# A change to a kernel

A Trainium2 kernel in Tile for eight cores. Each change is traced through the code before it is run; then its result is given, and at the end why.

## The inputs

From the reference program:

~~~python
D_MODEL = 1024
BATCH = 1
SEQ = 512
DEPTH = 2
N_MIXERS = 2
N_S5_LAYERS = (DEPTH + 1) // 2
N_ATTN_LAYERS = DEPTH // 2
S5_GROUP = 16
S5_GROUPS = D_MODEL // S5_GROUP
S5_STATE = 64
S5_DT_MIN = 1e-3
S5_DT_MAX = 1e-1
S5_EIG_CLIP = -1e-4
ATTN_HEAD_DIM = 64
ATTN_HEADS = D_MODEL // (2 * ATTN_HEAD_DIM)
Q_BLOCK = 128
REL_BUCKETS = 32
REL_MAX_DIST = 128
D_FF = 2816
CONV_WIDTH = 3
NORM_EPS = 1e-6
SUBLN_EPS = 1e-5
kernel_name = "hybrid_s5_diffattn_convffn_encoder"
~~~

The reference program's inputs, by name, type and shape, before any split over the cores:

~~~text
x: bfloat16 [1, 512, 1024]
rel_bias: bfloat16 [32, 8]
norm_mix_g: bfloat16 [2, 1024]
norm_ffn_g: bfloat16 [2, 1024]
final_norm_g: bfloat16 [1024]
s5_lambda_re: bfloat16 [1, 2, 64, 64]
s5_lambda_im: bfloat16 [1, 2, 64, 64]
s5_log_step: bfloat16 [1, 2, 64]
s5_b_re: bfloat16 [1, 2, 64, 64, 16]
s5_b_im: bfloat16 [1, 2, 64, 64, 16]
s5_c_re: bfloat16 [1, 2, 64, 16, 64]
s5_c_im: bfloat16 [1, 2, 64, 16, 64]
s5_d: bfloat16 [1, 1024]
s5_glu_w: bfloat16 [1, 1024, 1024]
s5_glu_b: bfloat16 [1, 1024]
attn_w_qkv: bfloat16 [1, 1024, 3072]
attn_lambda_q1: bfloat16 [1, 64]
attn_lambda_k1: bfloat16 [1, 64]
attn_lambda_q2: bfloat16 [1, 64]
attn_lambda_k2: bfloat16 [1, 64]
attn_subln_g: bfloat16 [1, 128]
attn_w_o: bfloat16 [1, 1024, 1024]
ffn_w_up: bfloat16 [2, 1024, 5632]
ffn_conv_w: bfloat16 [2, 3, 5632]
ffn_conv_b: bfloat16 [2, 5632]
ffn_w_down: bfloat16 [2, 2816, 1024]
~~~

## The kernel

This version passes the check below. Parts that the changes do not touch are left out, as marked.

~~~python
import math
import ml_dtypes
import numpy as np
import concourse.bass as bass
from concourse import mybir
BF = mybir.dt.bfloat16
F32 = mybir.dt.float32
A = mybir.AluOpType
AF = mybir.ActivationFunctionType
GROUPS = [list(range(8))]
ALL8 = ("core_a", "core_b", "hbm")
MAGIC = 12582912.0
TWO_PI = 2.0 * math.pi * (1.0 - 2.0**-22)
LAMBDA_INIT = 0.8 - 0.6 * math.exp(-0.3)
KT = [(0, 128), (128, 128), (256, 96)]
def input_shard_spec():
    return {
        "rel_bias": (None, ALL8),
        "s5_lambda_re": (None, None, ALL8, None),
        "s5_lambda_im": (None, None, ALL8, None),
        "s5_log_step": (None, None, ALL8),
        "s5_b_re": (None, None, ALL8, None, None),
# ... lines 23 to 28 left out
def _consts():
    bf = ml_dtypes.bfloat16
    ident = np.eye(128, dtype=np.float32)
    anti = ident[::-1].copy()
    sw = np.zeros((128, 128), np.float32)
# ... lines 34 to 36 left out
    cb = np.concatenate([ident, sw, anti, np.full((128, 128), 1.0 / 1024, np.float32), np.ones((128, 64), np.float32)], 1)
# ... lines 38 to 40 left out
    bucket = np.where(delta > 0, 16, 0) + np.where(n < 8, n, large)
    onehot = (np.arange(32)[:, None] == bucket[None, :]).astype(np.float32)
    f = np.zeros((128, 2 + 16 * 8 + 9 + 16 * 64), np.float32)
    f[:64, 0] = -1.0
    f[64:, 0] = 1.0
    f[:, 1] = -f[:, 0]
    eb = np.zeros((2, 8, 8), np.float32)
    eb[0] = 7 - np.arange(8)
    eb[1] = np.arange(8)
    f[:, 2:130] = eb.reshape(1, -1)
    f[:, 130:139] = np.arange(9)[None]
    ek = np.zeros((2, 8, 64), np.float32)
    ek[0] = np.arange(64)
    ek[1] = 63 - np.arange(64)
    f[:, 139:] = ek.reshape(1, -1)
    return cb.astype(bf), onehot.astype(bf), f
def kernel(tc, ins, outs):
    nc = tc.nc
    v, act, pe, pool, sp = nc.vector, nc.scalar, nc.tensor, nc.gpsimd, nc.sync
    out = outs[0]
    pid = nc.partition_id()
    cb_np, onehot_np, cf_np = _consts()
    cb_d = nc.inline_tensor(cb_np, name="cb_const")
    oh_d = nc.inline_tensor(onehot_np, name="oh_const")
    cf_d = nc.inline_tensor(cf_np, name="cf_const")
    bvec_d = nc.dram_tensor("bvec_scratch", [1, 1024], BF)
    with tc.sbuf_pool(name="sb", bufs=1) as sb, tc.psum_pool(name="ps", bufs=8) as pp:
        cur = [sb]
        def T(shape, dt, name, keep=False):
            return (sb if keep else cur[0]).tile(shape, dt, name=name)
        def PS():
            return pp.tile([128, 512], F32, name="ps", tag="ps")
        def after(ins, *others):
            for o in others:
                tc.add_manual_dep(
                    ins.ins, o.ins.name, mybir.DependencyInfo(mybir.DependencyClass.Sync, mybir.DependencyReason.DATA), reason="pace"
                )
            return ins
        s5_pool = tc.sbuf_pool(name="s5", bufs=1)
        cur[0] = s5_pool.__enter__()
        cb = T([128, 576], BF, "cb", keep=True)
        cf = T([128, 139 + 1024], F32, "cf")
        ident, sw, anti, ones_n, ones1 = cb[:, 0:128], cb[:, 128:256], cb[:, 256:384], cb[:, 384:512], cb[:, 512:576]
        sgn_n, sgn_p = cf[:, 0:1], cf[:, 1:2]
        praw = T([32, 2, 64], BF, "praw")
        lstep = T([128, 16], BF, "lstep")
        sp.dma_start(out=cb[:], in_=cb_d[:, :])
        for r, nm in ((0, "s5_lambda_re"), (16, "s5_lambda_im")):
            for h in range(2):
                sp.dma_start(out=praw[r : r + 16, h, :], in_=ins[nm][:, :, :, :].rearrange("a d g p -> (a d g) p"))
        sp.dma_start(out=lstep[:], in_=ins["s5_log_step"][:, :, :].rearrange("a d g -> (a d g)").partition_broadcast(128))
        sp.dma_start(out=cf[:], in_=cf_d[:, :])
        xf = T([128, 4, 1024], BF, "xf")
        xv = ins["x"][:, :, :].rearrange("b (k h j) c -> (b h) k j c", h=2, j=4)
        bx = T([128, 16, 16], BF, "bx")
        by = T([128, 16, 16], BF, "by")
        for t, lo, hi in ((bx, "s5_b_re", "s5_b_im"), (by, "s5_b_im", "s5_b_re")):
            for s, nm in ((0, lo), (64, hi)):
                act.dma_start(out=t[s : s + 64, :, :], in_=ins[nm][:, :, :, :, :].rearrange("a d g p c -> p (a d g) c"))
        for j in range(4):
            for h in range(2):
                sp.dma_start(out=xf[64 * h : 64 * h + 64, j, :], in_=xv[h][:, j, :])
        craw = T([128, 2, 2, 128], BF, "craw")
        for q, (lo, hi) in enumerate((("s5_c_re", "s5_c_im"), ("s5_c_im", "s5_c_re"))):
            for s, nm in ((0, lo), (64, hi)):
                act.dma_start(
                    out=craw[:, q, :, s : s + 64], in_=ins[nm][:, :, :, :, :].rearrange("a d g c p -> (g c) (a d) p")
                )
        xl = T([128, 4, 128], BF, "xl")
        for h in range(2):
            sp.dma_start(out=xl[64 * h : 64 * h + 64, :, :], in_=xv[h][:, :, bass.ds(pid * 128, 128)])
        gbc = T([128, 128], BF, "gbc")
        sp.dma_start(out=gbc[:], in_=ins["norm_mix_g"][0:1, bass.ds(pid * 128, 128)].rearrange("a c -> (a c)").partition_broadcast(128))
        dsk = T([16, 8], BF, "dsk")
        sp.dma_start(out=dsk[:], in_=ins["s5_d"][:, :].rearrange("a (g c) -> c (a g)", c=16))
        xrow = T([64, 1024], BF, "xrow", keep=True)
        sp.dma_start(out=xrow[:], in_=ins["x"][0, bass.ds(pid * 64, 64), :])
        vraw = T([48, 128], BF, "vraw", keep=True)
        for i, ap in enumerate(
            (ins["norm_ffn_g"][0], ins["norm_mix_g"][1], ins["norm_ffn_g"][1], ins["final_norm_g"][:], ins["s5_glu_b"][0])
        ):
            sp.dma_start(out=vraw[8 * i : 8 * i + 8, :], in_=ap.rearrange("(r c) -> r c", c=128))
        sp.dma_start(out=vraw[40:41, :], in_=ins["attn_subln_g"][:, :])
        brow = T([1, 1024], BF, "brow", keep=True)
        sp.dma_start(out=brow[:], in_=ins["s5_glu_b"][:, :])
        glw = [T([128, 4, 1024], BF, f"glw{i}", keep=True) for i in range(2)]
        for i in range(2):
            sp.dma_start(out=glw[i][:], in_=ins["s5_glu_w"][0, 512 * i : 512 * i + 512, :].rearrange("(t p) c -> p t c", p=128))
        cvraw = T([16, 352], BF, "cvraw", keep=True)
        for s in range(2):
            col = bass.ds(pid * 352 + s * 2816, 352)
            sp.dma_start(out=cvraw[6 * s : 6 * s + 6, :], in_=ins["ffn_conv_w"][:, :, col].rearrange("l k c -> (l k) c"))
            sp.dma_start(out=cvraw[12 + 2 * s : 14 + 2 * s, :], in_=ins["ffn_conv_b"][:, col])
        wup = [[T([128, 8, 352], BF, f"wup{l}{s}", keep=True) for s in range(2)] for l in range(2)]
        wdn = [T([128, 3, 1024], BF, f"wdn{l}", keep=True) for l in range(2)]
        wqkv = T([128, 8, 3, 128], BF, "wqkv", keep=True)
        wo = [T([128, 4, 1024], BF, f"wo{i}", keep=True) for i in range(2)]
        def load_up(l, *deps):
            for s in range(2):
                after(
                    sp.dma_start(
                        out=wup[l][s][:],
                        in_=ins["ffn_w_up"][l, :, bass.ds(pid * 352 + s * 2816, 352)].rearrange("(t p) c -> p t c", p=128),
                    ),
                    *deps,
                )
        def load_down(l, *deps):
            for k, (o, n) in enumerate(KT):
                after(sp.dma_start(out=wdn[l][0:n, k, :], in_=ins["ffn_w_down"][l, o : o + n, :]), *deps)
        load_up(0)
        relb = T([32, 1], BF, "relb", keep=True)
        oh = T([32, 1024], BF, "oh", keep=True)
        sp.dma_start(out=relb[:], in_=ins["rel_bias"][:, :])
        sp.dma_start(out=oh[:], in_=oh_d[:, :])
        lq = T([128, 4, 64], BF, "lq", keep=True)
        for i, nm in enumerate(("attn_lambda_q1", "attn_lambda_k1", "attn_lambda_q2", "attn_lambda_k2")):
            sp.dma_start(out=lq[:, i, :], in_=ins[nm][0].partition_broadcast(128))
        epsn = T([128, 1], F32, "epsn", keep=True)
        v.memset(epsn[:], 1e-6)
        epss = T([128, 1], F32, "epss", keep=True)
        v.memset(epss[:], 1e-5)
        pst = PS()
        pe.matmul(pst[:, 0:32], praw[:].rearrange("r h p -> r (h p)"), ident[0:32, 0:32], start=True, stop=True)
        lre = T([128, 16], F32, "lre")
        lim = T([128, 16], F32, "lim")
        v.tensor_scalar(lre[:], pst[:, 0:16], -1e-4, None, A.min)
        v.tensor_copy(lim[:], pst[:, 16:32])
        step = T([128, 16], F32, "step")
        act.activation(step[:], lstep[:], AF.Exp)
        sl = T([128, 16], F32, "sl")
        v.tensor_tensor(sl[:], step[:], lre[:], A.mult)
        tau = T([128, 16], F32, "tau")
        v.scalar_tensor_tensor(tau[:], lim[:], 1.0 / (2.0 * math.pi), step[:], A.mult, A.mult)
        def frac(dst, src, tmp):
            v.tensor_scalar(tmp, src, MAGIC, MAGIC, A.add, A.subtract)
            v.tensor_tensor(dst, src, tmp, A.subtract)
        tmp16 = T([128, 16], F32, "tmp16")
        frac(tau[:], tau[:], tmp16[:])
        NE = 17
        def be(ap, n):
            return ap.unsqueeze(2).broadcast_to([128, 16, n])
        eB = cf[:, 2:130].rearrange("p (d e) -> p d e", d=16)
        eC = cf[:, 130:139].unsqueeze(1).broadcast_to([128, 16, 9])
        marg = T([128, 16, NE], F32, "marg")
        v.tensor_tensor(marg[:, :, 0:8], be(sl[:], 8), eB, A.mult)
        v.tensor_tensor(marg[:, :, 8:17], be(sl[:], 9), eC, A.mult)
        mag = T([128, 16, NE], F32, "mag")
        act.activation(mag[:], marg[:], AF.Exp)
        targ = T([128, 2, 16, NE], F32, "targ")
        v.tensor_tensor(targ[:, 1, :, 0:8], be(tau[:], 8), eB, A.mult)
        v.tensor_tensor(targ[:, 1, :, 8:17], be(tau[:], 9), eC, A.mult)
        v.tensor_scalar(targ[:, 0], targ[:, 1], 0.25, None, A.add)
        ttmp = T([128, 2, 16, NE], F32, "ttmp")
        frac(targ[:], targ[:], ttmp[:])
        trig = T([128, 2, 16, NE], F32, "trig")
        act.activation(trig[:], targ[:], AF.Sin, scale=TWO_PI)
        ap_ = T([128, 2, 16, NE], F32, "apow")
        v.tensor_tensor(ap_[:], trig[:], mag[:].unsqueeze(1).broadcast_to([128, 2, 16, NE]), A.mult)
        den = T([128, 16], F32, "den")
        t1 = T([128, 16], F32, "t1_")
# ... lines 201 to 210 left out
        nr = T([128, 16], F32, "nr")
        v.tensor_scalar(nr[:], ap_[:, 0, :, 9], -1.0, None, A.add)
        ni = ap_[:, 1, :, 9]
        fr = T([128, 16], F32, "fr")
        fi = T([128, 16], F32, "fi")
        v.tensor_tensor(fr[:], nr[:], lrd[:], A.mult)
        v.tensor_tensor(t1[:], ni, lid[:], A.mult)
        v.tensor_tensor(fr[:], fr[:], t1[:], A.add)
        v.tensor_tensor(fi[:], ni, lrd[:], A.mult)
        v.tensor_tensor(t2[:], nr[:], lid[:], A.mult)
        v.tensor_tensor(fi[:], fi[:], t2[:], A.subtract)
        wre = T([128, 16, 8], F32, "wre")
        wim = T([128, 16, 8], F32, "wim")
        wt = T([128, 16, 8], F32, "wt")
        are, aim = ap_[:, 0, :, 0:8], ap_[:, 1, :, 0:8]
        v.tensor_tensor(wre[:], are, be(fr[:], 8), A.mult)
        v.tensor_tensor(wt[:], aim, be(fi[:], 8), A.mult)
        v.tensor_tensor(wre[:], wre[:], wt[:], A.subtract)
        v.tensor_tensor(wim[:], are, be(fi[:], 8), A.mult)
        wt2 = T([128, 16, 8], F32, "wt2")
        v.tensor_tensor(wt2[:], aim, be(fr[:], 8), A.mult)
        v.tensor_tensor(wim[:], wim[:], wt2[:], A.add)
        v.tensor_scalar(wim[:], wim[:], sgn_n, None, A.mult)
        bpa = T([128, 16, 8, 16], BF, "bpa")
        bpb = T([128, 16, 8, 16], BF, "bpb")
        def bc4(w_, n):
            return w_.unsqueeze(3).broadcast_to([128, 16, n, 16])
        def bb4(b_, n):
            return b_.unsqueeze(2).broadcast_to([128, 16, n, 16])
        pool.tensor_tensor(bpb[:], bc4(wim[:], 8), bb4(by[:], 8), A.mult)
        v.tensor_tensor(bpa[:], bc4(wre[:], 8), bb4(bx[:], 8), A.mult)
        pc = PS()
        for q in range(2):
            for d in range(2):
                o = (q * 2 + d) * 128
                pe.matmul(pc[:, o : o + 128], craw[:, q, d, :], ident, start=True, stop=True)
        cxy = T([128, 2, 16, 16], BF, "cxy")
        act.activation(cxy[:].rearrange("p q d c -> p (q d c)"), pc[:], AF.Copy)
        car = T([128, 16, 9], F32, "car")
        cai = T([128, 16, 9], F32, "cai")
        v.tensor_scalar(car[:], ap_[:, 0, :, 8:17], sgn_p, None, A.mult)
        v.tensor_scalar(cai[:], ap_[:, 1, :, 8:17], -1.0, None, A.mult)
        cpa = T([128, 16, 9, 16], BF, "cpa")
        cpb = T([128, 16, 9, 16], BF, "cpb")
        pool.tensor_tensor(cpb[:], bc4(cai[:], 9), bb4(cxy[:, 1], 9), A.mult)
        v.tensor_tensor(cpa[:], bc4(car[:], 9), bb4(cxy[:, 0], 9), A.mult)
        cp = T([128, 16, 9, 16], BF, "cp")
        v.tensor_tensor(cp[:], cpa[:], cpb[:], A.add)
        tau8 = T([128, 16], F32, "tau8")
        v.tensor_scalar(tau8[:], tau[:], 8.0, None, A.mult)
        frac(tau8[:], tau8[:], tmp16[:])
        rarg = T([128, 2, 16, 64], F32, "rarg")
        rtmp = T([128, 2, 16, 64], F32, "rtmp")
        eK = cf[:, 139:].rearrange("p (d k) -> p d k", d=16)
        v.tensor_tensor(rarg[:, 1], be(tau8[:], 64), eK, A.mult)
        v.tensor_scalar(rarg[:, 0], rarg[:, 1], 0.25, None, A.add)
        frac(rarg[:], rarg[:], rtmp[:])
        rot = T([128, 2, 16, 64], F32, "rot")
        act.activation(rot[:], rarg[:], AF.Sin, scale=TWO_PI)
        mm = T([128, 16, 64], F32, "mm")
        pool.tensor_copy(mm[:], be(mag[:, :, 16], 64))
        pool.memset(mm[:, 0:8, 0], 0.0)
        pool.memset(mm[:, 8:16, 63], 0.0)
        lhsb = T([128, 16, 256], BF, "lhsb")
        for dg in range(0, 16, 2):
            pt = PS()
            for e in range(2):
                o = pt[:, 256 * e : 256 * e + 256]
                pe.matmul(o, bpa[:, dg + e].rearrange("p e c -> p (e c)"), cb[:, 0:256], start=True, stop=False)
                pe.matmul(o, bpb[:, dg + e].rearrange("p e c -> p (e c)"), cb[:, 0:256], start=False, stop=True)
            act.activation(lhsb[:, dg : dg + 2, :].rearrange("p a b -> p (a b)"), pt[:], AF.Copy)
        bb0 = T([128, 16, 16], BF, "bb0")
        v.tensor_tensor(bb0[:, 0:8], bpa[:, 0:8, 7], bpb[:, 0:8, 7], A.add)
# ... lines 284 to 309 left out
        for i in range(8):
            act.dma_start(
                out=toep[16 * i : 16 * i + 16, :, :], in_=fl[:, :, 7 - i : 15 - i, :].rearrange("p g e c -> p g (e c)")
            )
        ssq = T([128, 4], F32, "ssq")
        junk = T([128, 1024], BF, "junk")
        junk2 = T([128, 1024], BF, "junk2")
        for j in range(4):
            if j % 2 == 0:
                act.activation(junk[:], xf[:, j, :], AF.Square, accum_out=ssq[:, j : j + 1])
            else:
                v.scalar_tensor_tensor(junk2[:], xf[:, j, :], 1.0, xf[:, j, :], A.mult, A.mult, accum_out=ssq[:, j : j + 1])
        rx = T([128, 4], F32, "rx")
        rxl = T([128, 4], F32, "rxl")
        act.activation(rxl[:], ssq[:], AF.Ln, bias=epsn[:], scale=1.0 / 1024)
        act.activation(rx[:], rxl[:], AF.Exp, scale=-0.5)
        xn = T([128, 8, 4, 16], BF, "xn")
        for j in range(4):
            v.scalar_tensor_tensor(
                xn[:, :, j, :],
                xl[:, j, :].rearrange("p (g c) -> p g c", g=8),
                rx[:, j : j + 1],
                gbc[:].rearrange("p (g c) -> p g c", g=8),
                A.mult,
                A.mult,
            )
        pu = PS()
        for g in range(8):
            for h in range(2):
                r = slice(64 * h, 64 * h + 64)
                pe.matmul(pu[r, 64 * g : 64 * g + 64], xn[r, g, :, :].rearrange("p j c -> p (j c)"), cb[r, 64 * h : 64 * h + 64], start=True, stop=True)
        u = T([128, 8, 64], BF, "u")
        v.tensor_copy(u[:].rearrange("p g k -> p (g k)"), pu[:])
        xs = T([128, 16, 64], BF, "xs")
        pool.memset(xs[:, 0:8, 0], 0.0)
        pool.memset(xs[:, 8:16, 63], 0.0)
        for d in range(2):
            p1, p2 = PS(), PS()
            for g in range(8):
                pe.matmul(p1[:, 64 * g : 64 * g + 64], lhsb[:, d * 8 + g, 0:128], u[:, g, :], start=True, stop=True)
            for g in range(8):
                pe.matmul(p2[:, 64 * g : 64 * g + 64], lhsb[:, d * 8 + g, 128:256], u[:, g, :], start=True, stop=True)
            cos = rot[:, 0, 8 * d : 8 * d + 8, :].rearrange("p g k -> p (g k)")
            sin = rot[:, 1, 8 * d : 8 * d + 8, :].rearrange("p g k -> p (g k)")
            mmd = mm[:, 8 * d : 8 * d + 8, :].rearrange("p g k -> p (g k)")
            q1 = T([128, 512], F32, f"q1{d}")
            q2 = T([128, 512], F32, f"q2{d}")
            zb = T([128, 512], BF, f"zb{d}")
            v.tensor_tensor(q1[:], p1[:], cos, A.mult)
            v.tensor_tensor(q2[:], p2[:], sin, A.mult)
            v.tensor_tensor(q1[:], q1[:], q2[:], A.add)
            if d == 0:
                v.tensor_tensor_scan(zb[:], mmd, q1[:], 0.0, A.mult, A.add)
            else:
                v.tensor_tensor_scan(zb[:][:, ::-1], mmd[:, ::-1], q1[:][:, ::-1], 0.0, A.mult, A.add)
            pz = PS()
            pe.matmul(pz[:], sw, zb[:], start=True, stop=True)
            q3 = T([128, 8, 64], BF, f"q3{d}")
            q4 = T([128, 8, 64], BF, f"q4{d}")
            v.tensor_tensor(q3[:].rearrange("p g k -> p (g k)"), zb[:], cos, A.mult)
            v.tensor_tensor(q4[:].rearrange("p g k -> p (g k)"), pz[:], sin, A.mult)
            if d == 0:
                v.tensor_tensor(xs[:, 0:8, 1:64], q3[:, :, 0:63], q4[:, :, 0:63], A.subtract)
            else:
                v.tensor_tensor(xs[:, 8:16, 0:63], q3[:, :, 1:64], q4[:, :, 1:64], A.subtract)
# ... lines 375 to 395 left out
        vec = T([128, 41], F32, "vec")
        v.tensor_copy(vec[:], pv[:, 0:41])
        sub_g = T([128, 1], F32, "sub_g")
        v.tensor_scalar(sub_g[:], vec[:, 40:41], 1.0 - LAMBDA_INIT, None, A.mult)
# ... lines 400 to 409 left out
        act.activation(xt_[:].rearrange("p a b -> p (a b)"), px[:], AF.Copy)
        def exchange(items):
            with tc.collective(replica_groups=GROUPS, shared_outs=[o for o, _, _ in items], sems=len(items)) as cc:
                for (o, i, kw), s in zip(items, cc.sems):
                    inc = cc.remote_dma_broadcast_einops(o, i, remote_sem=s, **kw)
                    cc.wait_inc(s, inc, acquire=[o])
        def gather_norm(hres, gcol, tag):
# ... lines 417 to 428 left out
            act.activation(rl[:], pn[:, 0:64], AF.Ln, bias=epsn[:])
            act.activation(rs[:], rl[:], AF.Exp, scale=-0.5)
# ... lines 431 to 457 left out
        load_down(0, glu_first)
        def rank_sum(res, drecv, tag):
            hn = T([128, 8, 64], F32, f"h{tag}")
            for q in range(4):
                pr = PS()
                for r in range(8):
                    pe.matmul(
                        pr[:, 0:128], ident, drecv[q][:, r, :, :].rearrange("p a t -> p (a t)"), start=(r == 0), stop=(r == 7)
                    )
                c = slice(2 * q, 2 * q + 2)
                v.tensor_tensor(hn[:, c, :], pr[:, 0:128].rearrange("p (a t) -> p a t", a=2), res[:, c, :], A.add)
            return hn
        def ffn(l, hin, ra, on_first=None):
            tag = f"f{l}"
            first = None
# ... lines 473 to 515 left out
        hin, ra = gather_norm(h1, 0, "a")
        def more(first):
            for i in range(3):
                after(
# ... lines 520 to 538 left out
        sp.dma_start(out=bvec_d[:, :], in_=bvec[:])
        mst = T([128, 896], BF, "mst")
        bsrc = bvec_d[0:1, 0:896]
        sp.dma_start(out=mst[:], in_=bass.AP(bsrc.tensor, bsrc.offset, [[1, 128], [1, 896]]))
# ... lines 543 to 584 left out
        for i in range(4):
# ... lines 586 to 621 left out
            ol = T([128, 1], F32, f"ol{i}")
            orr = T([128, 1], F32, f"or{i}")
            act.activation(ol[:], os_[:], AF.Ln, bias=epss[:], scale=1.0 / 128)
            act.activation(orr[:], ol[:], AF.Exp, scale=-0.5)
# ... lines 626 to 655 left out
        pn = PS()
# ... lines 657 to 665 left out
        fl_ = T([64, 1], F32, "fl_")
        frs = T([64, 1], F32, "frs")
        act.activation(fl_[:], pn[0:64, 0:1], AF.Ln, bias=epsn[0:64])
        act.activation(frs[:], fl_[:], AF.Exp, scale=-0.5)
# ... lines 670 to 675 left out
        sp.dma_start(out=ov, in_=oall[:].rearrange("p r a c -> p r (a c)"))
        late_pool.__exit__(None, None, None)
~~~

## The check

Each version is built for the chip and then run in the instruction-level simulator with its race detector on. The run must end, and the outputs must be finite and agree with the reference within bounds. A version can fail by a data race, a semaphore race, a deadlock, NaN or inf, wrong values, a read of memory that it has not written, or a refusal by the build. The simulator fills memory that was never written with NaN and refuses most reads of bytes that still belong to an earlier tile. Tile gives a tile its slot at its first write; tiles of one tag take their slots in the order in which the code first writes them, while other ready work may be reordered; a deadlock over slots is found when the kernel is built.

## Change 1, to the kernel above

~~~diff
--- before.py
+++ after.py
@@ -40,19 +40,14 @@
     large = 8 + sum((n >= t).astype(np.int64) for t in (12, 16, 23, 32, 46, 64, 91))
     bucket = np.where(delta > 0, 16, 0) + np.where(n < 8, n, large)
     onehot = (np.arange(32)[:, None] == bucket[None, :]).astype(np.float32)
-    f = np.zeros((128, 2 + 16 * 8 + 9 + 16 * 64), np.float32)
-    f[:64, 0] = -1.0
-    f[64:, 0] = 1.0
-    f[:, 1] = -f[:, 0]
-    eb = np.zeros((2, 8, 8), np.float32)
-    eb[0] = 7 - np.arange(8)
-    eb[1] = np.arange(8)
-    f[:, 2:130] = eb.reshape(1, -1)
-    f[:, 130:139] = np.arange(9)[None]
-    ek = np.zeros((2, 8, 64), np.float32)
-    ek[0] = np.arange(64)
-    ek[1] = 63 - np.arange(64)
-    f[:, 139:] = ek.reshape(1, -1)
+    f = np.zeros((128, 155), np.float32)
+    f[:64, 0] = 1.0
+    f[64:, 0] = -1.0
+    f[:, 2:10] = 7 - np.arange(8)
+    f[:, 10:18] = np.arange(8)
+    f[:, 18:27] = np.arange(9)
+    f[:, 27:91] = np.arange(64)
+    f[:, 91:155] = 63 - np.arange(64)
     return cb.astype(bf), onehot.astype(bf), f
 def kernel(tc, ins, outs):
     nc = tc.nc
@@ -79,42 +74,41 @@
         s5_pool = tc.sbuf_pool(name="s5", bufs=1)
         cur[0] = s5_pool.__enter__()
         cb = T([128, 576], BF, "cb", keep=True)
-        cf = T([128, 139 + 1024], F32, "cf")
+        cf = T([128, 155], F32, "cf")
         ident, sw, anti, ones_n, ones1 = cb[:, 0:128], cb[:, 128:256], cb[:, 256:384], cb[:, 384:512], cb[:, 512:576]
-        sgn_n, sgn_p = cf[:, 0:1], cf[:, 1:2]
+        sgn_p = cf[:, 0:1]
         praw = T([32, 2, 64], BF, "praw")
         lstep = T([128, 16], BF, "lstep")
-        sp.dma_start(out=cb[:], in_=cb_d[:, :])
+        xf = T([128, 4, 1024], BF, "xf")
+        xl = T([128, 4, 128], BF, "xl")
+        xv = ins["x"][:, :, :].rearrange("b (k h j) c -> (b h) k j c", h=2, j=4)
         for r, nm in ((0, "s5_lambda_re"), (16, "s5_lambda_im")):
-            for h in range(2):
-                sp.dma_start(out=praw[r : r + 16, h, :], in_=ins[nm][:, :, :, :].rearrange("a d g p -> (a d g) p"))
-        sp.dma_start(out=lstep[:], in_=ins["s5_log_step"][:, :, :].rearrange("a d g -> (a d g)").partition_broadcast(128))
+            sp.dma_start(
+                out=praw[r : r + 16, :, :],
+                in_=ins[nm][:, :, :, :].rearrange("a d g p -> (a d g) p").unsqueeze(1).broadcast_to([16, 2, 64]),
+            )
+        act.dma_start(out=cb[:], in_=cb_d[:, :])
+        act.dma_start(out=lstep[:], in_=ins["s5_log_step"][:, :, :].rearrange("a d g -> (a d g)").partition_broadcast(128))
+        for h in range(2):
+            pool.dma_start(out=xf[64 * h : 64 * h + 64, :, :], in_=xv[h])
         sp.dma_start(out=cf[:], in_=cf_d[:, :])
-        xf = T([128, 4, 1024], BF, "xf")
-        xv = ins["x"][:, :, :].rearrange("b (k h j) c -> (b h) k j c", h=2, j=4)
         bx = T([128, 16, 16], BF, "bx")
-        by = T([128, 16, 16], BF, "by")
-        for t, lo, hi in ((bx, "s5_b_re", "s5_b_im"), (by, "s5_b_im", "s5_b_re")):
-            for s, nm in ((0, lo), (64, hi)):
-                act.dma_start(out=t[s : s + 64, :, :], in_=ins[nm][:, :, :, :, :].rearrange("a d g p c -> p (a d g) c"))
-        for j in range(4):
-            for h in range(2):
-                sp.dma_start(out=xf[64 * h : 64 * h + 64, j, :], in_=xv[h][:, j, :])
-        craw = T([128, 2, 2, 128], BF, "craw")
-        for q, (lo, hi) in enumerate((("s5_c_re", "s5_c_im"), ("s5_c_im", "s5_c_re"))):
-            for s, nm in ((0, lo), (64, hi)):
-                act.dma_start(
-                    out=craw[:, q, :, s : s + 64], in_=ins[nm][:, :, :, :, :].rearrange("a d g c p -> (g c) (a d) p")
-                )
-        xl = T([128, 4, 128], BF, "xl")
+        for r, nm in ((0, "s5_b_re"), (64, "s5_b_im")):
+            sp.dma_start(out=bx[r : r + 64, :, :], in_=ins[nm][:, :, :, :, :].rearrange("a d g p c -> p (a d g) c"))
+        craw = T([128, 2, 128], BF, "craw")
+        for r, nm in ((0, "s5_c_re"), (64, "s5_c_im")):
+            act.dma_start(out=craw[:, :, r : r + 64], in_=ins[nm][:, :, :, :, :].rearrange("a d g c p -> (g c) (a d) p"))
         for h in range(2):
-            sp.dma_start(out=xl[64 * h : 64 * h + 64, :, :], in_=xv[h][:, :, bass.ds(pid * 128, 128)])
+            pool.dma_start(out=xl[64 * h : 64 * h + 64, :, :], in_=xv[h][:, :, bass.ds(pid * 128, 128)])
         gbc = T([128, 128], BF, "gbc")
-        sp.dma_start(out=gbc[:], in_=ins["norm_mix_g"][0:1, bass.ds(pid * 128, 128)].rearrange("a c -> (a c)").partition_broadcast(128))
+        pool.dma_start(out=gbc[:], in_=ins["norm_mix_g"][0:1, bass.ds(pid * 128, 128)].rearrange("a c -> (a c)").partition_broadcast(128))
         dsk = T([16, 8], BF, "dsk")
         sp.dma_start(out=dsk[:], in_=ins["s5_d"][:, :].rearrange("a (g c) -> c (a g)", c=16))
         xrow = T([64, 1024], BF, "xrow", keep=True)
         sp.dma_start(out=xrow[:], in_=ins["x"][0, bass.ds(pid * 64, 64), :])
+        glw = [T([128, 4, 1024], BF, f"glw{i}", keep=True) for i in range(2)]
+        for i in range(2):
+            sp.dma_start(out=glw[i][:], in_=ins["s5_glu_w"][0, 512 * i : 512 * i + 512, :].rearrange("(t p) c -> p t c", p=128))
         vraw = T([48, 128], BF, "vraw", keep=True)
         for i, ap in enumerate(
             (ins["norm_ffn_g"][0], ins["norm_mix_g"][1], ins["norm_ffn_g"][1], ins["final_norm_g"][:], ins["s5_glu_b"][0])
@@ -123,14 +117,18 @@
         sp.dma_start(out=vraw[40:41, :], in_=ins["attn_subln_g"][:, :])
         brow = T([1, 1024], BF, "brow", keep=True)
         sp.dma_start(out=brow[:], in_=ins["s5_glu_b"][:, :])
-        glw = [T([128, 4, 1024], BF, f"glw{i}", keep=True) for i in range(2)]
-        for i in range(2):
-            sp.dma_start(out=glw[i][:], in_=ins["s5_glu_w"][0, 512 * i : 512 * i + 512, :].rearrange("(t p) c -> p t c", p=128))
         cvraw = T([16, 352], BF, "cvraw", keep=True)
         for s in range(2):
             col = bass.ds(pid * 352 + s * 2816, 352)
             sp.dma_start(out=cvraw[6 * s : 6 * s + 6, :], in_=ins["ffn_conv_w"][:, :, col].rearrange("l k c -> (l k) c"))
             sp.dma_start(out=cvraw[12 + 2 * s : 14 + 2 * s, :], in_=ins["ffn_conv_b"][:, col])
+        relb = T([32, 1], BF, "relb", keep=True)
+        oh = T([32, 1024], BF, "oh", keep=True)
+        sp.dma_start(out=relb[:], in_=ins["rel_bias"][:, :])
+        sp.dma_start(out=oh[:], in_=oh_d[:, :])
+        lq = T([128, 4, 64], BF, "lq", keep=True)
+        for i, nm in enumerate(("attn_lambda_q1", "attn_lambda_k1", "attn_lambda_q2", "attn_lambda_k2")):
+            sp.dma_start(out=lq[:, i, :], in_=ins[nm][0].partition_broadcast(128))
         wup = [[T([128, 8, 352], BF, f"wup{l}{s}", keep=True) for s in range(2)] for l in range(2)]
         wdn = [T([128, 3, 1024], BF, f"wdn{l}", keep=True) for l in range(2)]
         wqkv = T([128, 8, 3, 128], BF, "wqkv", keep=True)
@@ -147,26 +145,16 @@
         def load_down(l, *deps):
             for k, (o, n) in enumerate(KT):
                 after(sp.dma_start(out=wdn[l][0:n, k, :], in_=ins["ffn_w_down"][l, o : o + n, :]), *deps)
-        load_up(0)
-        relb = T([32, 1], BF, "relb", keep=True)
-        oh = T([32, 1024], BF, "oh", keep=True)
-        sp.dma_start(out=relb[:], in_=ins["rel_bias"][:, :])
-        sp.dma_start(out=oh[:], in_=oh_d[:, :])
-        lq = T([128, 4, 64], BF, "lq", keep=True)
-        for i, nm in enumerate(("attn_lambda_q1", "attn_lambda_k1", "attn_lambda_q2", "attn_lambda_k2")):
-            sp.dma_start(out=lq[:, i, :], in_=ins[nm][0].partition_broadcast(128))
-        epsn = T([128, 1], F32, "epsn", keep=True)
-        v.memset(epsn[:], 1e-6)
-        epss = T([128, 1], F32, "epss", keep=True)
-        v.memset(epss[:], 1e-5)
+        def rsqrt(dst, src, eps):
+            pool.tensor_scalar(dst, src, eps, -0.5, A.add, A.pow)
         pst = PS()
         pe.matmul(pst[:, 0:32], praw[:].rearrange("r h p -> r (h p)"), ident[0:32, 0:32], start=True, stop=True)
+        step = T([128, 16], F32, "step")
+        act.activation(step[:], lstep[:], AF.Exp)
         lre = T([128, 16], F32, "lre")
         lim = T([128, 16], F32, "lim")
         v.tensor_scalar(lre[:], pst[:, 0:16], -1e-4, None, A.min)
         v.tensor_copy(lim[:], pst[:, 16:32])
-        step = T([128, 16], F32, "step")
-        act.activation(step[:], lstep[:], AF.Exp)
         sl = T([128, 16], F32, "sl")
         v.tensor_tensor(sl[:], step[:], lre[:], A.mult)
         tau = T([128, 16], F32, "tau")
@@ -175,27 +163,33 @@
             v.tensor_scalar(tmp, src, MAGIC, MAGIC, A.add, A.subtract)
             v.tensor_tensor(dst, src, tmp, A.subtract)
         tmp16 = T([128, 16], F32, "tmp16")
-        frac(tau[:], tau[:], tmp16[:])
         NE = 17
         def be(ap, n):
             return ap.unsqueeze(2).broadcast_to([128, 16, n])
-        eB = cf[:, 2:130].rearrange("p (d e) -> p d e", d=16)
-        eC = cf[:, 130:139].unsqueeze(1).broadcast_to([128, 16, 9])
+        def be2(ap, n):
+            return ap.rearrange("p (d g) -> p d g", d=2).unsqueeze(3).broadcast_to([128, 2, 8, n])
+        def dgx(ap):
+            return ap.rearrange("p (d g) e -> p d g e", d=2)
+        eB = cf[:, 2:18].rearrange("p (d e) -> p d e", d=2).unsqueeze(2).broadcast_to([128, 2, 8, 8])
+        eC = cf[:, 18:27].unsqueeze(1).broadcast_to([128, 16, 9])
+        eK = cf[:, 27:155].rearrange("p (d k) -> p d k", d=2).unsqueeze(2).broadcast_to([128, 2, 8, 64])
         marg = T([128, 16, NE], F32, "marg")
-        v.tensor_tensor(marg[:, :, 0:8], be(sl[:], 8), eB, A.mult)
+        v.tensor_tensor(dgx(marg[:, :, 0:8]), be2(sl[:], 8), eB, A.mult)
         v.tensor_tensor(marg[:, :, 8:17], be(sl[:], 9), eC, A.mult)
         mag = T([128, 16, NE], F32, "mag")
         act.activation(mag[:], marg[:], AF.Exp)
+        frac(tau[:], tau[:], tmp16[:])
         targ = T([128, 2, 16, NE], F32, "targ")
-        v.tensor_tensor(targ[:, 1, :, 0:8], be(tau[:], 8), eB, A.mult)
+        v.tensor_tensor(dgx(targ[:, 1, :, 0:8]), be2(tau[:], 8), eB, A.mult)
         v.tensor_tensor(targ[:, 1, :, 8:17], be(tau[:], 9), eC, A.mult)
         v.tensor_scalar(targ[:, 0], targ[:, 1], 0.25, None, A.add)
         ttmp = T([128, 2, 16, NE], F32, "ttmp")
         frac(targ[:], targ[:], ttmp[:])
         trig = T([128, 2, 16, NE], F32, "trig")
         act.activation(trig[:], targ[:], AF.Sin, scale=TWO_PI)
-        ap_ = T([128, 2, 16, NE], F32, "apow")
-        v.tensor_tensor(ap_[:], trig[:], mag[:].unsqueeze(1).broadcast_to([128, 2, 16, NE]), A.mult)
+        tau8 = T([128, 16], F32, "tau8")
+        v.tensor_scalar(tau8[:], tau[:], 8.0, None, A.mult)
+        frac(tau8[:], tau8[:], tmp16[:])
         den = T([128, 16], F32, "den")
         t1 = T([128, 16], F32, "t1_")
         t2 = T([128, 16], F32, "t2_")
@@ -208,6 +202,15 @@
         lid = T([128, 16], F32, "lid")
         v.tensor_tensor(lrd[:], lre[:], rden[:], A.mult)
         v.tensor_tensor(lid[:], lim[:], rden[:], A.mult)
+        ap_ = T([128, 2, 16, NE], F32, "apow")
+        v.tensor_tensor(ap_[:], trig[:], mag[:].unsqueeze(1).broadcast_to([128, 2, 16, NE]), A.mult)
+        rarg = T([128, 2, 16, 64], F32, "rarg")
+        rtmp = T([128, 2, 16, 64], F32, "rtmp")
+        pool.tensor_tensor(dgx(rarg[:, 1]), be2(tau8[:], 64), eK, A.mult)
+        mm = T([128, 16, 64], F32, "mm")
+        pool.tensor_copy(mm[:], be(mag[:, :, 16], 64))
+        pool.memset(mm[:, 0:8, 0], 0.0)
+        pool.memset(mm[:, 8:16, 63], 0.0)
         nr = T([128, 16], F32, "nr")
         v.tensor_scalar(nr[:], ap_[:, 0, :, 9], -1.0, None, A.add)
         ni = ap_[:, 1, :, 9]
@@ -215,71 +218,147 @@
         fi = T([128, 16], F32, "fi")
         v.tensor_tensor(fr[:], nr[:], lrd[:], A.mult)
         v.tensor_tensor(t1[:], ni, lid[:], A.mult)
-        v.tensor_tensor(fr[:], fr[:], t1[:], A.add)
         v.tensor_tensor(fi[:], ni, lrd[:], A.mult)
         v.tensor_tensor(t2[:], nr[:], lid[:], A.mult)
+        v.tensor_tensor(fr[:], fr[:], t1[:], A.add)
         v.tensor_tensor(fi[:], fi[:], t2[:], A.subtract)
         wre = T([128, 16, 8], F32, "wre")
         wim = T([128, 16, 8], F32, "wim")
         wt = T([128, 16, 8], F32, "wt")
+        wt2 = T([128, 16, 8], F32, "wt2")
         are, aim = ap_[:, 0, :, 0:8], ap_[:, 1, :, 0:8]
         v.tensor_tensor(wre[:], are, be(fr[:], 8), A.mult)
         v.tensor_tensor(wt[:], aim, be(fi[:], 8), A.mult)
+        v.tensor_tensor(wim[:], are, be(fi[:], 8), A.mult)
+        v.tensor_tensor(wt2[:], aim, be(fr[:], 8), A.mult)
         v.tensor_tensor(wre[:], wre[:], wt[:], A.subtract)
-        v.tensor_tensor(wim[:], are, be(fi[:], 8), A.mult)
-        wt2 = T([128, 16, 8], F32, "wt2")
-        v.tensor_tensor(wt2[:], aim, be(fr[:], 8), A.mult)
-        v.tensor_tensor(wim[:], wim[:], wt2[:], A.add)
-        v.tensor_scalar(wim[:], wim[:], sgn_n, None, A.mult)
+        v.scalar_tensor_tensor(wim[:], wim[:], -1.0, wt2[:], A.mult, A.subtract)
+        pby = PS()
+        pe.matmul(pby[:, 0:256], sw, bx[:].rearrange("p a c -> p (a c)"), start=True, stop=True)
+        by = T([128, 16, 16], BF, "by")
+        act.activation(by[:].rearrange("p a c -> p (a c)"), pby[:, 0:256], AF.Copy)
+        pc = PS()
+        for d in range(2):
+            pe.matmul(pc[:, d * 128 : d * 128 + 128], craw[:, d, :], ident, start=True, stop=True)
+            for s in (0, 64):
+                pe.matmul(
+                    pc[s : s + 64, 256 + d * 128 : 384 + d * 128], craw[:, d, 64 - s : 128 - s], ident, start=True, stop=True
+                )
+        cxy = T([128, 2, 16, 16], BF, "cxy")
+        act.activation(cxy[:, 0].rearrange("p d c -> p (d c)"), pc[:, 0:256], AF.Identity, scale=sgn_p)
+        act.activation(cxy[:, 1].rearrange("p d c -> p (d c)"), pc[:, 256:512], AF.Copy)
+        def bc4(w_, n, d):
+            return w_[:, 8 * d : 8 * d + 8].unsqueeze(3).broadcast_to([128, 8, n, 16])
+        def bb4(b_, n, d):
+            return b_[:, 8 * d : 8 * d + 8].unsqueeze(2).broadcast_to([128, 8, n, 16])
         bpa = T([128, 16, 8, 16], BF, "bpa")
         bpb = T([128, 16, 8, 16], BF, "bpb")
-        def bc4(w_, n):
-            return w_.unsqueeze(3).broadcast_to([128, 16, n, 16])
-        def bb4(b_, n):
-            return b_.unsqueeze(2).broadcast_to([128, 16, n, 16])
-        pool.tensor_tensor(bpb[:], bc4(wim[:], 8), bb4(by[:], 8), A.mult)
-        v.tensor_tensor(bpa[:], bc4(wre[:], 8), bb4(bx[:], 8), A.mult)
-        pc = PS()
-        for q in range(2):
-            for d in range(2):
-                o = (q * 2 + d) * 128
-                pe.matmul(pc[:, o : o + 128], craw[:, q, d, :], ident, start=True, stop=True)
-        cxy = T([128, 2, 16, 16], BF, "cxy")
-        act.activation(cxy[:].rearrange("p q d c -> p (q d c)"), pc[:], AF.Copy)
-        car = T([128, 16, 9], F32, "car")
-        cai = T([128, 16, 9], F32, "cai")
-        v.tensor_scalar(car[:], ap_[:, 0, :, 8:17], sgn_p, None, A.mult)
-        v.tensor_scalar(cai[:], ap_[:, 1, :, 8:17], -1.0, None, A.mult)
+        pool.tensor_tensor(bpb[:, 8:16], bc4(wim[:], 8, 1), bb4(by[:], 8, 1), A.mult)
+        v.tensor_tensor(bpa[:, 0:8], bc4(wre[:], 8, 0), bb4(bx[:], 8, 0), A.mult)
+        v.tensor_tensor(bpb[:, 0:8], bc4(wim[:], 8, 0), bb4(by[:], 8, 0), A.mult)
+        ssq = T([128, 4], F32, "ssq")
+        junk = T([128, 1024], BF, "junk")
+        junk2 = T([128, 1024], BF, "junk2")
+        for j in range(3):
+            act.activation(junk[:], xf[:, j, :], AF.Square, accum_out=ssq[:, j : j + 1])
+        v.scalar_tensor_tensor(junk2[:], xf[:, 3, :], 1.0, xf[:, 3, :], A.mult, A.mult, accum_out=ssq[:, 3:4])
+        rx = T([128, 4], F32, "rx")
+        rsqrt(rx[:], ssq[:], 1024e-6)
+        xn = T([128, 8, 4, 16], BF, "xn")
+        v.tensor_tensor(
+            xn[:],
+            xl[:].rearrange("p j (g c) -> p g j c", g=8),
+            gbc[:].rearrange("p (g c) -> p g c", g=8).unsqueeze(2).broadcast_to([128, 8, 4, 16]),
+            A.mult,
+        )
+        rxb = T([128, 4, 16], BF, "rxb")
+        v.tensor_scalar(rxb[:], rx[:].unsqueeze(2).broadcast_to([128, 4, 16]), 32.0, None, A.mult)
+        pu = PS()
+        prx = PS()
+        for g in range(8):
+            for h in range(2):
+                r = slice(64 * h, 64 * h + 64)
+                pe.matmul(pu[r, 64 * g : 64 * g + 64], xn[r, g, :, :].rearrange("p j c -> p (j c)"), cb[r, 64 * h : 64 * h + 64], start=True, stop=True)
+        for h in range(2):
+            r = slice(64 * h, 64 * h + 64)
+            pe.matmul(prx[r, 0:64], rxb[r].rearrange("p j c -> p (j c)"), cb[r, 64 * h : 64 * h + 64], start=True, stop=True)
+        rxt = T([128, 64], BF, "rxt")
+        v.tensor_copy(rxt[:], prx[:, 0:64])
+        u = T([128, 8, 64], BF, "u")
+        v.tensor_tensor(
+            u[:], pu[:].rearrange("p (g k) -> p g k", g=8), rxt[:].unsqueeze(1).broadcast_to([128, 8, 64]), A.mult
+        )
+        lhsb = T([128, 16, 128], BF, "lhsb")
+        def make_lhsb(d):
+            for q in range(2):
+                pt = PS()
+                for e in range(4):
+                    dg = 8 * d + 4 * q + e
+                    o = pt[:, 128 * e : 128 * e + 128]
+                    pe.matmul(o, bpa[:, dg].rearrange("p e c -> p (e c)"), ident, start=True, stop=False)
+                    pe.matmul(o, bpb[:, dg].rearrange("p e c -> p (e c)"), ident, start=False, stop=True)
+                act.activation(lhsb[:, 8 * d + 4 * q : 8 * d + 4 * q + 4, :].rearrange("p a b -> p (a b)"), pt[:], AF.Copy)
+        p1 = [None, None]
+        p1b = [T([128, 512], BF, f"p1b{d}") for d in range(2)]
+        p2 = [None, None]
+        def drive(d):
+            p1[d] = PS()
+            for g in range(8):
+                pe.matmul(p1[d][:, 64 * g : 64 * g + 64], lhsb[:, d * 8 + g, :], u[:, g, :], start=True, stop=True)
+            act.activation(p1b[d][:], p1[d][:], AF.Copy)
+            p2[d] = PS()
+            pe.matmul(p2[d][:], sw, p1b[d][:], start=True, stop=True)
+        rot = T([128, 2, 16, 64], BF, "rot")
+        def rot_args():
+            v.tensor_scalar(rtmp[:, 1], rarg[:, 1], MAGIC, None, A.add)
+            v.tensor_scalar(rarg[:, 0], rarg[:, 1], 0.25, None, A.add)
+            v.tensor_scalar(rtmp[:, 0], rarg[:, 0], MAGIC, None, A.add)
+            for c in range(2):
+                v.scalar_tensor_tensor(rarg[:, c], rtmp[:, c], -MAGIC, rarg[:, c], A.add, A.subtract)
+        rot_args()
+        act.activation(rot[:], rarg[:], AF.Sin, scale=-TWO_PI)
+        make_lhsb(0)
+        drive(0)
+        v.tensor_tensor(bpa[:, 8:16], bc4(wre[:], 8, 1), bb4(bx[:], 8, 1), A.mult)
+        make_lhsb(1)
+        drive(1)
+        xs = T([128, 16, 64], BF, "xs")
+        pool.memset(xs[:, 0:8, 0], 0.0)
+        pool.memset(xs[:, 8:16, 63], 0.0)
         cpa = T([128, 16, 9, 16], BF, "cpa")
         cpb = T([128, 16, 9, 16], BF, "cpb")
-        pool.tensor_tensor(cpb[:], bc4(cai[:], 9), bb4(cxy[:, 1], 9), A.mult)
-        v.tensor_tensor(cpa[:], bc4(car[:], 9), bb4(cxy[:, 0], 9), A.mult)
         cp = T([128, 16, 9, 16], BF, "cp")
-        v.tensor_tensor(cp[:], cpa[:], cpb[:], A.add)
-        tau8 = T([128, 16], F32, "tau8")
-        v.tensor_scalar(tau8[:], tau[:], 8.0, None, A.mult)
-        frac(tau8[:], tau8[:], tmp16[:])
-        rarg = T([128, 2, 16, 64], F32, "rarg")
-        rtmp = T([128, 2, 16, 64], F32, "rtmp")
-        eK = cf[:, 139:].rearrange("p (d k) -> p d k", d=16)
-        v.tensor_tensor(rarg[:, 1], be(tau8[:], 64), eK, A.mult)
-        v.tensor_scalar(rarg[:, 0], rarg[:, 1], 0.25, None, A.add)
-        frac(rarg[:], rarg[:], rtmp[:])
-        rot = T([128, 2, 16, 64], F32, "rot")
-        act.activation(rot[:], rarg[:], AF.Sin, scale=TWO_PI)
-        mm = T([128, 16, 64], F32, "mm")
-        pool.tensor_copy(mm[:], be(mag[:, :, 16], 64))
-        pool.memset(mm[:, 0:8, 0], 0.0)
-        pool.memset(mm[:, 8:16, 63], 0.0)
-        lhsb = T([128, 16, 256], BF, "lhsb")
-        for dg in range(0, 16, 2):
-            pt = PS()
-            for e in range(2):
-                o = pt[:, 256 * e : 256 * e + 256]
-                pe.matmul(o, bpa[:, dg + e].rearrange("p e c -> p (e c)"), cb[:, 0:256], start=True, stop=False)
-                pe.matmul(o, bpb[:, dg + e].rearrange("p e c -> p (e c)"), cb[:, 0:256], start=False, stop=True)
-            act.activation(lhsb[:, dg : dg + 2, :].rearrange("p a b -> p (a b)"), pt[:], AF.Copy)
         bb0 = T([128, 16, 16], BF, "bb0")
+        pool.tensor_tensor(cpb[:, 8:16], bc4(ap_[:, 1, :, 8:17], 9, 1), bb4(cxy[:, 1], 9, 1), A.mult)
+        def flat(t, d):
+            return t[:, 8 * d : 8 * d + 8, :].rearrange("p g k -> p (g k)")
+        q1, q2, q3, q4, zb, pz = {}, {}, {}, {}, {}, {}
+        def scan(d):
+            q1[d] = T([128, 512], BF, f"q1{d}")
+            q2[d] = T([128, 512], BF, f"q2{d}")
+            zb[d] = T([128, 512], BF, f"zb{d}")
+            v.tensor_tensor(q1[d][:], p1b[d][:], flat(rot[:, 0], d), A.mult)
+            v.tensor_tensor(q2[d][:], p2[d][:], flat(rot[:, 1], d), A.mult)
+            v.tensor_tensor(q1[d][:], q1[d][:], q2[d][:], A.add)
+            if d == 0:
+                v.tensor_tensor_scan(zb[d][:], flat(mm, d), q1[d][:], 0.0, A.mult, A.add)
+            else:
+                v.tensor_tensor_scan(zb[d][:][:, ::-1], flat(mm, d)[:, ::-1], q1[d][:][:, ::-1], 0.0, A.mult, A.add)
+            pz[d] = PS()
+            pe.matmul(pz[d][:], sw, zb[d][:], start=True, stop=True)
+        def unrotate(d):
+            q3[d] = T([128, 8, 64], BF, f"q3{d}")
+            q4[d] = T([128, 8, 64], BF, f"q4{d}")
+            v.tensor_tensor(q3[d][:].rearrange("p g k -> p (g k)"), zb[d][:], flat(rot[:, 0], d), A.mult)
+            v.tensor_tensor(q4[d][:].rearrange("p g k -> p (g k)"), pz[d][:], flat(rot[:, 1], d), A.mult)
+            if d == 0:
+                v.tensor_tensor(xs[:, 0:8, 1:64], q3[d][:, :, 0:63], q4[d][:, :, 0:63], A.subtract)
+            else:
+                v.tensor_tensor(xs[:, 8:16, 0:63], q3[d][:, :, 1:64], q4[d][:, :, 1:64], A.subtract)
+        v.tensor_tensor(cpa[:, 0:8], bc4(ap_[:, 0, :, 8:17], 9, 0), bb4(cxy[:, 0], 9, 0), A.mult)
+        v.tensor_tensor(cpb[:, 0:8], bc4(ap_[:, 1, :, 8:17], 9, 0), bb4(cxy[:, 1], 9, 0), A.mult)
+        v.tensor_tensor(cpa[:, 8:16], bc4(ap_[:, 0, :, 8:17], 9, 1), bb4(cxy[:, 0], 9, 1), A.mult)
+        v.tensor_tensor(cp[:], cpa[:], cpb[:], A.subtract)
         v.tensor_tensor(bb0[:, 0:8], bpa[:, 0:8, 7], bpb[:, 0:8, 7], A.add)
         v.tensor_tensor(bb0[:, 8:16], bpa[:, 8:16, 0], bpb[:, 8:16, 0], A.add)
         fl = T([16, 8, 15, 16], BF, "fl")
@@ -308,70 +387,14 @@
             v.tensor_tensor(fl[:, g0 : g0 + 4, 7, :], pbv[:, :, 0, :], z0[:], A.add)
         toep = T([128, 8, 128], BF, "toep")
         for i in range(8):
-            act.dma_start(
+            (sp if i % 2 else pool).dma_start(
                 out=toep[16 * i : 16 * i + 16, :, :], in_=fl[:, :, 7 - i : 15 - i, :].rearrange("p g e c -> p g (e c)")
             )
-        ssq = T([128, 4], F32, "ssq")
-        junk = T([128, 1024], BF, "junk")
-        junk2 = T([128, 1024], BF, "junk2")
-        for j in range(4):
-            if j % 2 == 0:
-                act.activation(junk[:], xf[:, j, :], AF.Square, accum_out=ssq[:, j : j + 1])
-            else:
-                v.scalar_tensor_tensor(junk2[:], xf[:, j, :], 1.0, xf[:, j, :], A.mult, A.mult, accum_out=ssq[:, j : j + 1])
-        rx = T([128, 4], F32, "rx")
-        rxl = T([128, 4], F32, "rxl")
-        act.activation(rxl[:], ssq[:], AF.Ln, bias=epsn[:], scale=1.0 / 1024)
-        act.activation(rx[:], rxl[:], AF.Exp, scale=-0.5)
-        xn = T([128, 8, 4, 16], BF, "xn")
-        for j in range(4):
-            v.scalar_tensor_tensor(
-                xn[:, :, j, :],
-                xl[:, j, :].rearrange("p (g c) -> p g c", g=8),
-                rx[:, j : j + 1],
-                gbc[:].rearrange("p (g c) -> p g c", g=8),
-                A.mult,
-                A.mult,
-            )
-        pu = PS()
-        for g in range(8):
-            for h in range(2):
-                r = slice(64 * h, 64 * h + 64)
-                pe.matmul(pu[r, 64 * g : 64 * g + 64], xn[r, g, :, :].rearrange("p j c -> p (j c)"), cb[r, 64 * h : 64 * h + 64], start=True, stop=True)
-        u = T([128, 8, 64], BF, "u")
-        v.tensor_copy(u[:].rearrange("p g k -> p (g k)"), pu[:])
-        xs = T([128, 16, 64], BF, "xs")
-        pool.memset(xs[:, 0:8, 0], 0.0)
-        pool.memset(xs[:, 8:16, 63], 0.0)
-        for d in range(2):
-            p1, p2 = PS(), PS()
-            for g in range(8):
-                pe.matmul(p1[:, 64 * g : 64 * g + 64], lhsb[:, d * 8 + g, 0:128], u[:, g, :], start=True, stop=True)
-            for g in range(8):
-                pe.matmul(p2[:, 64 * g : 64 * g + 64], lhsb[:, d * 8 + g, 128:256], u[:, g, :], start=True, stop=True)
-            cos = rot[:, 0, 8 * d : 8 * d + 8, :].rearrange("p g k -> p (g k)")
-            sin = rot[:, 1, 8 * d : 8 * d + 8, :].rearrange("p g k -> p (g k)")
-            mmd = mm[:, 8 * d : 8 * d + 8, :].rearrange("p g k -> p (g k)")
-            q1 = T([128, 512], F32, f"q1{d}")
-            q2 = T([128, 512], F32, f"q2{d}")
-            zb = T([128, 512], BF, f"zb{d}")
-            v.tensor_tensor(q1[:], p1[:], cos, A.mult)
-            v.tensor_tensor(q2[:], p2[:], sin, A.mult)
-            v.tensor_tensor(q1[:], q1[:], q2[:], A.add)
-            if d == 0:
-                v.tensor_tensor_scan(zb[:], mmd, q1[:], 0.0, A.mult, A.add)
-            else:
-                v.tensor_tensor_scan(zb[:][:, ::-1], mmd[:, ::-1], q1[:][:, ::-1], 0.0, A.mult, A.add)
-            pz = PS()
-            pe.matmul(pz[:], sw, zb[:], start=True, stop=True)
-            q3 = T([128, 8, 64], BF, f"q3{d}")
-            q4 = T([128, 8, 64], BF, f"q4{d}")
-            v.tensor_tensor(q3[:].rearrange("p g k -> p (g k)"), zb[:], cos, A.mult)
-            v.tensor_tensor(q4[:].rearrange("p g k -> p (g k)"), pz[:], sin, A.mult)
-            if d == 0:
-                v.tensor_tensor(xs[:, 0:8, 1:64], q3[:, :, 0:63], q4[:, :, 0:63], A.subtract)
-            else:
-                v.tensor_tensor(xs[:, 8:16, 0:63], q3[:, :, 1:64], q4[:, :, 1:64], A.subtract)
+        load_up(0)
+        scan(0)
+        scan(1)
+        unrotate(0)
+        unrotate(1)
         ysb = T([64, 8, 2, 64], BF, "ysb")
         for gh in range(2):
             py = PS()
@@ -396,7 +419,7 @@
         vec = T([128, 41], F32, "vec")
         v.tensor_copy(vec[:], pv[:, 0:41])
         sub_g = T([128, 1], F32, "sub_g")
-        v.tensor_scalar(sub_g[:], vec[:, 40:41], 1.0 - LAMBDA_INIT, None, A.mult)
+        v.tensor_scalar(sub_g[:], vec[:, 40:41], (1.0 - LAMBDA_INIT) * math.sqrt(128.0), None, A.mult)
         pcv = PS()
         for t, (o, n) in enumerate(KT):
             pe.matmul(pcv[0:n, 16 * t : 16 * t + 16], cvraw[:, o : o + n], ident[0:16, 0:16], start=True, stop=True)
@@ -426,8 +449,8 @@
                     pe.matmul(pn[:, 0:64], ones_n, sq[:, 2 * q + a, :], start=(q == 0 and a == 0), stop=(q == 3 and a == 1))
             rl = T([128, 64], F32, f"rl{tag}")
             rs = T([128, 64], BF, f"rs{tag}")
-            act.activation(rl[:], pn[:, 0:64], AF.Ln, bias=epsn[:])
-            act.activation(rs[:], rl[:], AF.Exp, scale=-0.5)
+            v.tensor_copy(rl[:], pn[:, 0:64])
+            rsqrt(rs[:], rl[:], 1e-6)
             ra = T([128, 8, 64], BF, f"ra{tag}")
             exchange(
                 [(hin[q][:], hs[q // 2][:, q % 2, :], dict(repeat="R p t -> S p R t")) for q in range(8)]
@@ -619,10 +642,8 @@
             oj = T([128, 128], BF, f"oj{i}")
             os_ = T([128, 1], F32, f"os{i}")
             act.activation(oj[:], po[:, 0:128], AF.Square, accum_out=os_[:])
-            ol = T([128, 1], F32, f"ol{i}")
             orr = T([128, 1], F32, f"or{i}")
-            act.activation(ol[:], os_[:], AF.Ln, bias=epss[:], scale=1.0 / 128)
-            act.activation(orr[:], ol[:], AF.Exp, scale=-0.5)
+            rsqrt(orr[:], os_[:], 128e-5)
             od = T([128, 128], BF, f"od{i}")
             v.tensor_scalar(od[:], ident, orr[:], None, A.mult)
             pot = PS()
@@ -665,8 +686,8 @@
                 pe.matmul(po[ct // 4][0:64, 128 * (ct % 4) : 128 * (ct % 4) + 128], hb[:, ct, :], gd[:, ct, :], start=True, stop=True)
         fl_ = T([64, 1], F32, "fl_")
         frs = T([64, 1], F32, "frs")
-        act.activation(fl_[:], pn[0:64, 0:1], AF.Ln, bias=epsn[0:64])
-        act.activation(frs[:], fl_[:], AF.Exp, scale=-0.5)
+        v.tensor_copy(fl_[:], pn[0:64, 0:1])
+        rsqrt(frs[:], fl_[:], 1e-6)
         osend = T([64, 2, 512], BF, "osend")
         v.tensor_scalar(osend[:, 0, :], po[0][0:64, :], frs[:], None, A.mult)
         act.activation(osend[:, 1, :], po[1][0:64, :], AF.Copy, scale=frs[:])
~~~

### Trace

1. Hunks, in the diff's order.
- `_consts`: `f` shrinks from 1163 to 155 columns; one sign column remains.
- Loads: `cf`, `praw`, `xf`, `bx`, `craw`, `xl`, `gbc` change queue or shape; the `by` load and half of `craw` go. `glw`, `relb`, `oh`, `lq` and `load_up(0)` move.
- `epsn`, `epss` go; `rsqrt` on `pool` with `A.pow` arrives.
- Exponents: `be2`, `dgx`, new `eB`, `eC`, `eK`; `tau8`, `rarg`, `mm` move up; `wim` loses `sgn_n`.
- `by` comes from PSUM tile `pby`; `cxy` from `pc`; products are split by `d`.
- Norm of `x`: `rx`, `rxb`, `prx`, `rxt` scale `u` instead of `xn`.
- `lhsb` halves; `make_lhsb`, `drive`, `p1b`, `rot` in BF, `rot_args`, `scan`, `unrotate`; `toep` DMAs change queue.
- `sub_g`, `rs`, `orr`, `frs` use `rsqrt`.

2. Constants. Does every slice find its old values? `f[:, 2:10] = 7 - np.arange(8)` serves d=0 and `f[:, 10:18]` d=1; viewed `[128,2,8]` and broadcast over g, these equal the old `eb[d,g,e]`. `18:27` holds 0..8. `27:91` holds 0..63 and `91:155` holds 63..0. The end is 155, the width of `cf`. `sgn_p` was `f[:,1]`: +1 on the top half, -1 below; column 0 now holds just that. All match.

3. Loads. `praw[r:r+16, :, :]` is [16,2,64] and its source is [16,64] widened to [16,2,64]; a DMA source may repeat, by the Trainium skill's page "DMA: Bandwidth & Descriptors". Rows 0..15 and 16..31 both get written. `xv[h]` is [64,4,1024], and two `pool` DMAs fill partitions 0..63 and 64..127 of `xf`. `craw` columns 0:64 get c_re and 64:128 get c_im, [128,2,64] each. `bx` gets re above and im below. Nothing is left unwritten. `pool` DMAs with `bass.ds(pid * 128, 128)` change only the queue; no transpose is involved, so no HWDGE-only feature is asked for.

4. Sign of `wim`. The old value was -(are·fi + aim·fr) on top and + below, with `by` = [im; re]. The new line `v.scalar_tensor_tensor(wim[:], wim[:], -1.0, wt2[:], A.mult, A.subtract)` gives -(wim + wt2) everywhere. Then `by` must be [im; -re]. It is `matmul(sw, bx)`, that is swᵀ·bx. The lines filling `sw` are left out. The passing code fixes the sign: it uses cos·p1 + sin·p2 with p2 = swᵀ·p1 to rotate the drive by e^(-iθ), which needs swᵀ[re; im] = [im; -re]. The unrotation q3 - q4 then gives e^(+iθ), consistently. So `bpb` is -im·wim on top and +re·wim below, as before.

5. C products. Old: `cpa` = are·[cre; -cim], `cpb` = -aim·[cim; cre], added. New: `cxy[:, 0]` is scaled by `sgn_p`, and `cp` is `cpa - cpb`. For s=0 the lhsT is `craw[:, d, 64:128]`, im into rows 0..63; for s=64 it is `craw[:, d, 0:64]`, re into rows 64..127. Columns reach 256+128+128 = 512, one bank. Could a `start=True` clear a live group? Each group is a single matmul that already wrote its result, and `first_mm` clears bits and not data, by the Trainium skill's page "PSUM — Partial Sum Buffer". The identity holds.

6. Input norm. (ssq + 1024e-6)^-0.5 is the wanted value divided by 32; `rxb` multiplies by 32. For h, `pu[64h+(j,c), g, k]` is the transpose of `xn[64h+k, g, j, c]`, and `prx[64h+(j,c), k]` is `rxb[64h+k, j, c]`. The row scale meets the right k and j: h=0,k=0, h=0,k=31 and h=1,k=63 all use the same mapping. `u` reads one PSUM tensor and SBUF `rxt`. The two `prx` products land in different quadrants, which also covers their row tiles. `ssq` columns 0..2 come from ScalarE and 3 from VectorE; all four are written before `rsqrt`.

7. Rotation. `rtmp` is rounded to F32 by its write, so `rtmp - MAGIC` is round(x), and `rarg` becomes round(x) - x. `scale=-TWO_PI` restores the sign. Channel 0 is read for `rtmp[:, 0]` after its +0.25 write; channel 1 is overwritten only in the loop, after channel 0 took its copy. |argument| stays at or below half a turn. `rarg[:, 1]` is written by `pool` from `tau8` after its `frac`; Tile orders these.

8. `lhsb` and drive. For d=0, q=0, e=0 the index dg is 0; the middle d=0, q=1, e=3 gives 7; the last d=1, q=1, e=3 gives 15. Four 128-column outputs fill one bank, each accumulating its pair before the next start. `make_lhsb(0)` needs `bpa[:,0:8]` and `bpb[:,0:8]`, written earlier; `bpa[:,8:16]` precedes `make_lhsb(1)`, and `pool` writes `bpb[:,8:16]`. p2 = swᵀ·p1 equals the old second half, apart from rounding of `p1b`.

9. PSUM slots, 8 of tag "ps". Could the held tiles starve later ones? `p1[d]` is freed by `p1b`. `p2[0]` and `p2[1]` stay until `scan`, across the left-out `fl` section, leaving six slots. The printed part of that section evacuates through `pbv` and `z0` without needing `scan`. `pz[0]` and `pz[1]` follow, each after its own `q2`; `unrotate` frees them before `py`. The printed lines show no cycle.

10. Other norms. GpSimd cannot touch PSUM: `rl` and `fl_` are copied by `v` first, `os_` is SBUF, so each `rsqrt` source is SBUF. With `ones_n` = 1/1024, `rs` and `frs` need eps 1e-6 unscaled. `orr` lacks sqrt(128), which `sub_g` supplies; where they meet is left out. Does anything still name `epsn`, `epss` or `sgn_n`? Every printed user was replaced; unprinted lines remain unjudged. The Trainium skill does not say whether GpSimd takes `A.pow`; nothing printed forbids it.

11. Precision. `rot`, `q1`, `q2`, `p1b` and `rxt` are now BF, while the scan factor `mm` stays F32 and `ssq` accumulates in F32. Relative errors of about 2^-9 per product join a path whose `zb`, `xs` and `u` were BF already. Is a bound crossed? No printed line shows a growing factor, since the magnitudes decay.

12. Remaining moves. `toep` DMAs write disjoint 16-partition rows, eight of them. `load_up(0)` still precedes its reader in code order. Space falls: `cf` loses 4032 bytes, `lhsb` 4096 and `rot` 4096 per partition, while `p1b` adds 2048.

13. Weighing. No fault was found. The riskiest new access is `pool.tensor_scalar(dst, src, eps, -0.5, A.add, A.pow)`, whose PSUM hazard is closed by `v.tensor_copy(rl[:], pn[:, 0:64])`. The next is the sign through `sw`, closed by the passing rotation. The forecast is a pass, with bf16 rounding and pow on GpSimd as remaining doubts.

Verdict before the run: it passes the check (chance of passing: 80 in 100).

### Result

The version was refused by the build.

~~~text
AssertionError: tensor_scalar on nc.gpsimd: op0=add and op1=pow must each be one of bypass, add, subtract, mult, max, min, is_equal, is_gt, is_ge, is_le, is_lt, the Pool engine's TENSOR_SCALAR op set (neuron-cc: NCC_IXCG966 "Instruction engine check failed (Pool)"; a bit-vector op pair is a Vector-engine-only form there, NCC_IBIR766). not_equal and the bit-vector ops run on nc.vector.tensor_scalar; divide, pow, mod and abs_max on neither engine's tensor_scalar
~~~

## Trying a fix

The message refuses a `tensor_scalar` on `nc.gpsimd` with op0=add and op1=pow. Pow is outside the Pool list, and the last clause says neither engine's `tensor_scalar` takes it, so moving the line to `v` would not help. The change brought it in with `pool.tensor_scalar(dst, src, eps, -0.5, A.add, A.pow)`, the body of `rsqrt`. Its four printed calls, for `rx`, `rs`, `orr` and `frs`, all meet it, and the `rx` call comes first. A repair can supply (src + eps)^-0.5 from operations the passing kernel used. An add on `v`, then `AF.Ln` and `AF.Exp` with scale -0.5, does so. Mending the helper covers all four calls, keeps the new eps values and the factors 32 and sqrt(128), and needs no `epsn` or `epss` tile.

~~~diff
--- before.py
+++ after.py
@@ -147,5 +147,7 @@
                 after(sp.dma_start(out=wdn[l][0:n, k, :], in_=ins["ffn_w_down"][l, o : o + n, :]), *deps)
         def rsqrt(dst, src, eps):
-            pool.tensor_scalar(dst, src, eps, -0.5, A.add, A.pow)
+            v.tensor_scalar(src, src, eps, None, A.add)
+            act.activation(src, src, AF.Ln)
+            act.activation(dst, src, AF.Exp, scale=-0.5)
         pst = PS()
         pe.matmul(pst[:, 0:32], praw[:].rearrange("r h p -> r (h p)"), ident[0:32, 0:32], start=True, stop=True)
~~~

No pow is left in any printed line. The sources `ssq`, `rl`, `os_` and `fl_` are F32 SBUF tiles whose printed code reads them nowhere after the call, so overwriting them in place is harmless, and Tile orders the three operations. No tile or byte is added. The sums are positive, so Ln is finite. What remains is that the refusal stopped the build early: a slot deadlock, a left-out user of a removed name or bf16 rounding may still show. Chance of passing: 77 in 100.

The patched version passed the check.

The pass confirms that pow in `tensor_scalar` was the build's only objection and that the bf16 rounding stays in bounds; the patched version was not run on a chip. The patch cures the fault and adds no forced order. It gives up a part of the change: the inverse square root returns to `AF.Ln` and `AF.Exp` on ScalarE and the add goes to `v`. The new eps values and the missing `epsn` and `epss` tiles stay. No other printed line uses pow.

## Why change 1 failed

The rule that decides the case comes from the message: the builder checks both ops of a `tensor_scalar` against the set of the engine that it is placed on, and one op outside that set refuses the whole instruction. Before the change these lines were protected because the printed inverse square roots were made on ScalarE, by `AF.Ln` and then `AF.Exp` with scale -0.5, and no printed `tensor_scalar` ran on `pool`.

On a chip. The build refuses this version, so no program exists and nothing reaches a chip.

The trace in hindsight. Step 10 went wrong. It reached the right line and then closed on "nothing printed forbids it". Step 13 ranked that call as the riskiest new access but closed only its PSUM side, with `v.tensor_copy(rl[:], pn[:, 0:64])`; the legality of the op stayed open, named only as a remaining doubt. Its "No fault was found" and its forecast of a pass were wrong. Step 1 also errs, without bearing on the result, where it says that `sub_g` uses `rsqrt`: its line only gains the factor `math.sqrt(128.0)`, and the printed calls of `rsqrt` make `rx`, `rs`, `orr` and `frs`.

The printed code gave a warning, though not the op list. In the printed lines of the passing kernel, the calls written on `pool` are only `tensor_tensor` with `A.mult`, `tensor_copy` and `memset`. As far as the printed lines show, both `tensor_scalar` on `pool` and `A.pow` were therefore new in this change, and an engineer knowing the builder's op set would have refused the pair.

The doubt about bf16 rounding in steps 11 and 13 did not come true: the patched version keeps those tiles and passed.

Step 12's byte count is right as far as it goes: `cf` loses 1008 columns of 4 bytes, 4032. It leaves out other size changes, which do not bear on this result.

To carry over. When a change adds a `tensor_scalar`, gives it a new op or moves it to another engine, check each of op0 and op1 against the op set that the builder allows for that instruction on that engine; checking that the operands lie in SBUF does not settle it.
